# A change to a kernel

A Trainium2 kernel in raw Bass. Each change is traced through the code before it is run; then its result is given, and at the end why.

## The inputs

From the reference program:

~~~python
D_MODEL = 1024
BATCH = 1
SEQ = 256
DEPTH = 1
N_MIXERS = 2
MLSTM_HEADS = 4
MLSTM_DK = 128
MLSTM_DV = D_MODEL // MLSTM_HEADS
MLSTM_CHUNK = 128
QK_WIDTH = MLSTM_HEADS * MLSTM_DK
V_WIDTH = MLSTM_HEADS * MLSTM_DV
N_GATE_COLS = 4 * MLSTM_HEADS
MLSTM_IN_WIDTH = 2 * QK_WIDTH + 2 * V_WIDTH + N_GATE_COLS
FORGET_BIAS = 3.0
POOL_WINDOWS = (2, 4, 8, 16)
POOL_GROUPS = len(POOL_WINDOWS)
POOL_GROUP_WIDTH = D_MODEL // POOL_GROUPS
D_FF = 4 * D_MODEL
PLE_DIM = 256
N_MLSTM_LAYERS = (DEPTH + N_MIXERS - 1) // N_MIXERS
N_POOL_LAYERS = DEPTH // N_MIXERS
EPS = 1e-6
CHUNK = 64
Q_BLOCK = 128
FOX_HEADS = 8
FOX_HEAD_DIM = 64
FOX_WIDTH = FOX_HEADS * FOX_HEAD_DIM
RWKV_HEADS = 8
RWKV_HEAD_DIM = 64
RWKV_WIDTH = RWKV_HEADS * RWKV_HEAD_DIM
W_LORA = 64
A_LORA = 64
G_LORA = 128
GN_EPS = 64e-5
PEER_HEADS = 8
PEER_N_KEYS = 128
PEER_N_EXPERTS = PEER_N_KEYS * PEER_N_KEYS
PEER_HALF = 128
PEER_TOPK = 16
PEER_TOKEN_BLOCK = 128
DN_ALPHA = (2 * DEPTH) ** 0.25
LN_EPS = 1e-5
def setup_inputs(seed=0):
    out = dict(first_inputs(seed))
    for name, value in second_inputs(seed + 1).items():
        if name != "x":
            out[name + "_2"] = value
    return out
def setup_inputs(seed=0):
    import zlib
    import numpy as np
    out = dict(_drawn_inputs(seed))
    spreads = {}
    factors = {'norm_ple': 5.877,
     'ple_gate_b': 26.945,
     'fox_f_bias_2': 38.144,
     'rwkv_w2_2': 8.0,
     'rwkv_k_k_2': 37.732,
     'rwkv_k_a_2': 3.901,
     'rwkv_ln_g_2': 4.872,
     'rwkv_ln_b_2': 33.527,
     'ln1_b_2': 3.963,
     'ln2_b_2': 5.682}
    for name, (base, spread) in spreads.items():
        noise = np.random.default_rng([zlib.crc32(name.encode()), seed]).standard_normal(out[name].shape)
        drawn = base * np.exp(spread * noise) if base else spread * noise
        out[name] = __import__('jax').numpy.asarray(drawn.astype(out[name].dtype))
    for name, factor in factors.items():
        out[name] = (out[name] * factor).astype(out[name].dtype)
    return out
~~~

## The kernel

This version passes the check below. Parts that the changes do not touch are left out, as marked.

~~~python
from contextlib import ExitStack
import concourse.bass as bass
from concourse import mybir
ALU = mybir.AluOpType
ACT = mybir.ActivationFunctionType
F32 = mybir.dt.float32
F32R = mybir.dt.float32r
BF16 = mybir.dt.bfloat16
U32 = mybir.dt.uint32
AX_X = mybir.AxisListType.X
P = 128
S = 256
NT = S // P
D = 1024
# ... lines 15 to 17 left out
GN_EPS = 64e-5
# ... lines 19 to 21 left out
RH, RN = 8, 64
CH_T = 64
NCH = S // CH_T
NPAIR = RH // 2
RW_CHUNKS = (3 * RH * RN + 64 + 64 + 128) // P
DECAY = 0.6065306597126334
NEG = -1.0e30
BLK = 16
PH, NK, TOPK = 8, 128, 16
# ... lines 31 to 36 left out
FIRST = {}
_at = 0
for _name, _n in COUNTS:
    FIRST[_name] = _at
    _at += _n
N_ITEMS = _at
RING = 4
# ... lines 44 to 52 left out
INVERSE = [
# ... lines 54 to 63 left out
def evacuated(upto, adds):
    return sum(r[3] == adds for r in INVERSE[:upto + 1])
def bass_blocks(nc, weights, x_in, p_in, vec_in, rows_in, gate_w_in, lora_in, mb_in, fb_in, out):
    with ExitStack() as ctx:
        base = 16512
        slab = ctx.enter_context(nc.sbuf_tensor("slab", [P, 53208], F32))
        def at(name, shape, dt, offset):
            return nc.alloc_sbuf_tensor_at(name, shape, dt, offset=base + offset)
# ... lines 72 to 75 left out
        WH = at("WH", [P, RING, D], F32R, 40960)
        WL = at("WL", [P, RING, D], F32R, 57344)
# ... lines 78 to 80 left out
        ident = at("ident", [P, P], F32, C0 + 1024)
# ... lines 82 to 88 left out
        eps_c = at("eps_c", [P, 4], F32, C0 + 7296)
        A0 = 81664
        M0 = A0 + 114688
        mask_m = at("mask_m", [P, 2, 2, S], F32, M0)
        fpt = at("fpt", [P, 2, 384], F32, M0)
# ... lines 94 to 100 stand in the diff
        XS = at("XS", [P, NT, D], F32, A0)
        qkT = at("qkT", [P, 2 * MH, S], F32, A0 + 8192)
        v1 = at("v1", [P, NT, MH, MDV + 1], F32, A0 + 16384)
        og = at("og", [P, NT, D], F32, A0 + 24640)
        hacc = at("hacc", [P, NT, D], F32, A0 + 32832)
# ... lines 106 to 121 left out
        SGP = at("SGP", [P, NT, D], F32, A0 + 88064)
# ... lines 123 to 126 left out
        SG = at("SG", [P, NT, 2 * D], F32, A0 + 8192)
        YFH = at("YFH", [P, 4, S], F32R, A0 + 24576)
        YFL = at("YFL", [P, 4, S], F32R, A0 + 28672)
        YRH = at("YRH", [P, 4, S], F32R, A0 + 32768)
        YRL = at("YRL", [P, 4, S], F32R, A0 + 36864)
# ... lines 132 to 137 left out
        BK = at("BK", [P, NPAIR, NCH, 2, CH_T], F32, A0 + 40960)
        CR = at("CR", [P, NPAIR, NCH, 2, CH_T], F32, A0 + 49152)
        PK = at("PK", [P, NCH, 2, NPAIR, P], F32, A0 + 57344)
        BKT = at("BKT", [P, NCH, NPAIR, P], F32, A0 + 73728)
        UV = at("UV", [P, NCH, NPAIR, P], F32, A0 + 81920)
        SH = at("SH", [P, RW_CHUNKS, S], F32, A0 + 90112)
        Z = at("Z", [P, RW_CHUNKS, S + 1], F32, A0 + 57344)
        T = [at(f"T{k}", [P, 4, S], F32, A0 + 57344 + 4096 * k) for k in range(8)]
        GG = at("GG", [P, 4, S], F32, A0 + 104448)
# ... lines 147 to 157 stand in the diff
        S2T = at("S2T", [P, NPAIR, P], F32, A0 + 102400)
        LG1 = at("LG1", [P, D], F32, A0 + 24576)
        LB1 = at("LB1", [P, D], F32, A0 + 28672)
        HS = at("HS", [P, NK, S], F32, A0)
# ... lines 162 to 182 left out
        LG2 = at("LG2", [P, D], F32, 16384)
        LB2 = at("LB2", [P, D], F32, 20480)
        PS = ctx.enter_context(nc.psum_tensor("PS", [P, 8, 512], F32))
        sems = {}
        def sem(name):
            if name not in sems:
                sems[name] = ctx.enter_context(nc.semaphore(name))
            return sems[name]
        w_landed = [sem(f"w_landed{i}") for i in range(RING)]
        w_hi, w_lo, w_used = sem("w_hi"), sem("w_lo"), sem("w_used")
        def col(name, c):
            k = VEC[name] + c
            return vec[:, k:k + 1]
        def plain(ap):
            return ap.bitcast(F32)
        ALL = {}
        def after(name, n=1):
# ... lines 200 to 203 left out
        def _(sp):
# ... lines 205 to 208 left out
            with sp.Fori(1, N_ITEMS // RING) as i:
                for slot in range(RING):
                    n = i * RING
                    sp.wait_ge(w_lo, n + (slot + 1 - RING))
                    sp.dma_start(RAW[:, slot, :], weights[bass.ds(n + slot, 1)].rearrange("a p d -> p (a d)")).then_inc(w_landed[slot], 16)
            for n in range(full, N_ITEMS):
                sp.wait_ge(w_lo, n + 1 - RING)
                sp.dma_start(RAW[:, n % RING, :], weights[n]).then_inc(w_landed[n % RING], 16)
            for t in range(NT):
                sp.wait_ge(sem("y_ready"), t + 1)
# ... lines 219 to 221 left out
        def _(pool):
            made = sem("pool_made")
            count = [0]
            def link(ins):
                count[0] += 1
                ins.then_inc(made, 1)
                pool.wait_ge(made, count[0])
            def keep(view, pattern, base, cm, op, fill=0.0):
                link(nc.gpsimd.affine_select(out=view, in_=view, compare_op=op, fill=fill, base=base,
                                             pattern=pattern, channel_multiplier=cm))
# ... lines 232 to 243 left out
            keep(mask_f[:, :], [[-1, S]], P, 1, ALU.is_ge, NEG)
            link(nc.gpsimd.memset(mask_r[:, :], 1.0))
            for half in range(2):
                v = mask_r[64 * half:64 * half + 64, :]
                keep(v[:, 0:64], [[1, 64]], -1, -1, ALU.is_ge)
                keep(v[:, 64:128], [[1, 64]], 0, -1, ALU.is_ge)
            link(nc.gpsimd.memset(blk_ones[:, :], 0.0))
# ... lines 251 to 262 stand in the diff
                nc.gpsimd.tensor_tensor(WL[:, slot, :], RAW[:, slot, :], plain(WH[:, slot, :]),
                                        ALU.subtract).then_inc(w_lo, 1)
            full = (N_ITEMS // RING) * RING
            with pool.Fori(0, N_ITEMS // RING) as i:
# ... lines 267 to 271 left out
        def _(act):
            A = nc.scalar.activation
            feed_at = [0]
            def split_high(n, slot, used=None):
                act.wait_ge(w_landed[slot], landed_value(n))
                if used is not None:
                    act.wait_ge(w_used, used)
                nc.scalar.copy(WH[:, slot, :], RAW[:, slot, :]).then_inc(w_hi, 1)
            def landed_value(n):
                return 16 * (n // RING + 1)
            def feed(last):
                while feed_at[0] <= min(last + RING - 1, N_ITEMS - 1):
                    n = feed_at[0]
                    split_high(n, n % RING, n + 1 - RING if n >= RING else None)
                    feed_at[0] += 1
            def used(n):
                feed(n)
                act.wait_ge(w_used, n + 1)
# ... lines 290 to 295 left out
            act.dma_start(nfin[:, :], rows_in[0:1, :].broadcast_to([P, D])).then_inc(sem("nfin_landed"), 16)
            def root(r, src, dst, msem):
                act.wait_ge(sem("ms_ready"), msem)
                A(dst, src, ACT.Sqrt).then_inc(sem("sq_ready"), 1)
            def sumsq(r, h_sem, h_val):
                act.wait_ge(sem(h_sem), h_val)
                for t in range(NT):
                    A(XS[:, t, :], H[:, t, :], ACT.Square, accum_out=ST[:, 2 * r + t:2 * r + t + 1]).then_inc(
                        sem("ss_ready"), 1)
            def evac_high(r, gain):
                for c in range(KC):
                    act.wait_ge(sem("tr_ready"), 4 * r + c // 2 + 1)
                    src = PS[:, 4 + c // 2, (c % 2) * S:(c % 2 + 1) * S]
                    A(XH[:, c, :], src, ACT.Copy, scale=col(gain, c) if gain else 1.0).then_inc(sem("xh_ready"), 1)
# ... lines 310 to 312 left out
            nc.scalar.copy(FWH[:, :, :], gw[:, :, 16:24]).then_inc(sem("gwh_ready"), 1)
# ... lines 314 to 388 left out
            A(fr[:, 1, :], fr[:, 0, :], ACT.Abs).then_inc(sem("f_act"), 1)
            act.wait_ge(sem("f_act"), 1)
            A(fr[:, 1, :], fr[:, 1, :], ACT.Exp, scale=-1.0).then_inc(sem("f_act"), 1)
            act.wait_ge(sem("f_act"), 2)
            A(fr[:, 1, :], fr[:, 1, :], ACT.Ln, bias=eps_c[0:FH, 0:1]).then_inc(sem("f_act"), 1)
# ... lines 394 to 401 left out
            nc.scalar.copy(GG[:, :, :].rearrange("p c s -> p (c s)"), PS[:, 0:2, :].rearrange("p b n -> p (b n)")).then_inc(
# ... lines 403 to 407 left out
            A(T[2][:, :, :], T[2][:, :, :], ACT.Exp, scale=-DECAY).then_inc(sem("gdec_ready"), 1)
# ... lines 409 to 425 left out
            def f_pt(h):
# ... lines 427 to 429 left out
                nc.scalar.copy(fpt[:, h % 2, :], PS[:, 6 + h % 2, 0:384]).then_inc(sem("fpt_ready"), 1)
# ... lines 431 to 436 left out
            nc.scalar.copy(YFH[:, :, :].rearrange("p c s -> p (c s)"), PS[:, 0:2, :].rearrange("p b n -> p (b n)")).then_inc(
                sem("yfh_ready"), 1)
            act.wait_ge(sem("bkt_mm"), 1)
            nc.scalar.copy(BKT[:, :, :, :].rearrange("p c q n -> p (c q n)"),
                           PS[:, 0:4, :].rearrange("p b n -> p (b n)")).then_inc(sem("bkt_ready"), 1)
# ... lines 442 to 464 stand in the diff
            act.dma_start(LB1[:, :], rows_in[3:4, :].broadcast_to([P, D])).then_inc(sem("ln1_landed"), 16)
            evac_high(T_MERGED, None)
            feed(FIRST["w_o"] + 7)
            def layer_norm(k, h_val, ms_val):
                act.wait_ge(sem("h_ready"), h_val)
                for t in range(NT):
                    A(XS[:, t, :], H[:, t, :], ACT.Copy, accum_out=ST[:, 80 + 2 * k + t:81 + 2 * k + t]).then_inc(
                        sem("sum_ready"), 1)
                for t in range(NT):
                    act.wait_ge(sem("xc_ready"), 2 * k + t + 1)
# ... lines 475 to 481 stand in the diff
                nc.scalar.copy(QH[:, m, :], PS[:, 4 + m % 4, 0:S]).then_inc(sem("qh_ready"), 1)
            used(FIRST["keys"] + 1)
            for t in range(NT):
                nc.scalar.copy(SC[:, t, :, :].rearrange("p l k -> p (l k)"),
                               PS[:, 4 * t:4 * t + 4, :].rearrange("p b n -> p (b n)")).then_inc(sem("u_bank_free"), 1)
            U0 = FIRST["u"]
            feed(U0 - 1 + 1)
            assert feed_at[0] == U0 + RING
            def u_evac(i, half, static):
                act.wait_ge(w_used, U0 + 4 * i + 2 * half + 2)
# ... lines 492 to 499 left out
            def split_high_dyn(first, rel, c):
                slot = (first + c) % RING
                act.wait_ge(w_landed[slot], 16 * ((first + c) // RING + 1) + 4 * (rel - c))
                act.wait_ge(w_used, rel + (first + 1 - RING))
                nc.scalar.copy(WH[:, slot, :], RAW[:, slot, :]).then_inc(w_hi, 1)
# ... lines 505 to 507 left out
            A(be[:, :, :, :], be[:, :, :, :], ACT.Exp).then_inc(sem("bexp_ready"), 1)
# ... lines 509 to 512 left out
            nc.scalar.copy(GT[:, :], PS[:, 3, 0:S]).then_inc(sem("ijgT_ready"), 1)
# ... lines 514 to 516 left out
            act.wait_ge(w_used, FIRST["v_table"])
            act.dma_start(LG2[:, :], rows_in[4:5, :].broadcast_to([P, D])).then_inc(sem("ln2_landed"), 16)
            act.dma_start(LB2[:, :], rows_in[5:6, :].broadcast_to([P, D])).then_inc(sem("ln2_landed"), 16)
            V0 = FIRST["v_table"]
            def c_high(j, slot, first=False):
                if not first:
                    act.wait_ge(w_used, j + (V0 + 1 - RING))
# ... lines 524 to 534 left out
            act.wait_ge(sem("gated"), 2 * S // 8)
            for c in range(4):
                c_high(NK // 2 + c, c)
            with act.Fori(NK // 8, NK // 4 - 1) as i:
# ... lines 539 to 545 stand in the diff
            tp = nc.tensor.transpose
            def transposes(r, src, name, value):
                if value is not None:
                    pe.wait_ge(sem(name), value)
                for c in range(KC):
                    for t in range(NT):
                        last = tp(PS[:, 4 + c // 2, (c % 2) * S + t * P:(c % 2) * S + (t + 1) * P],
# ... lines 553 to 555 left out
            def split(pairs, dst, start, stop):
                for k, (a, b) in enumerate(pairs):
                    last = mm(dst, a, b, start=start and k == 0, stop=stop and k == len(pairs) - 1)
                return last
            def form_a(first, groups, per_group, xh, xl, bank=lambda g: 2 * (g % 2), free=None, seed=None, ready=None):
                n = first
                for g in range(groups):
                    if free:
                        free(g)
                    if seed:
                        seed(g)
                    for i in range(per_group):
                        if ready and g == 0:
                            ready(i)
                        pe.wait_ge(w_lo, n + 1)
                        for kk in range(2):
                            k = 2 * i + kk
                            wh = WH[:, n % RING, kk * 512:(kk + 1) * 512]
                            wl = WL[:, n % RING, kk * 512:(kk + 1) * 512]
                            for t in range(NT):
                                h, l = xh[:, k, t * P:(t + 1) * P], xl[:, k, t * P:(t + 1) * P]
                                last = split([(h, wh), (h, wl), (l, wh)], PS[:, bank(g) + t, :],
                                             k == 0 and not seed, k == 2 * per_group - 1)
                        last.then_inc(w_used, 1)
                        n += 1
            def form_b(first, count, place, free):
                for m in range(count):
                    n = first + m
                    free(m)
                    pe.wait_ge(w_lo, n + 1)
                    for k in range(KC):
                        wh, wl = WH[:, n % RING, k * P:(k + 1) * P], WL[:, n % RING, k * P:(k + 1) * P]
                        last = split([(wh, XH[:, k, :]), (wh, XL[:, k, :]), (wl, XH[:, k, :])], place(m),
                                     k == 0, k == KC - 1)
                    last.then_inc(w_used, 1)
            def wait(name, value):
                if value > 0:
                    pe.wait_ge(sem(name), value)
# ... lines 594 to 722 left out
            wait("bon_ready", 1)
            wait("gate_out", 4)
            def f_scores(h):
                b = 64 * (h % 2)
                wait("fmax_ready", h - 1)
                for t in range(NT):
                    n = (t + 1) * P
                    dst = PS[:, 4 + h % 2, t * P:t * P + n]
# ... lines 731 to 765 left out
            for c in range(NCH):
                for h2 in range(2):
                    b = 64 * h2
                    for q in range(NPAIR):
                        last = mm(PS[:, 2 * c + h2, q * P:(q + 1) * P],
                                  BK[b:b + 64, q, c, :, :].rearrange("p a t -> p (a t)"),
                                  CR[b:b + 64, q, c, :, :].rearrange("p a t -> p (a t)"), start=True, stop=True)
                    last.then_inc(sem("sc_mm"), 1)
            wait("vp_ready", 1)
            for c in range(NCH):
                for q in range(NPAIR):
                    last = tp(PS[:, 4 + c, q * P:(q + 1) * P], BK[:, q, c, :, :].rearrange("p a t -> p (a t)"),
# ... lines 778 to 818 stand in the diff
                    last = mm(PS[:, 3, q * P:(q + 1) * P], BKT[:, c, q, :], UV[:, c, q, :], start=True, stop=True)
                last.then_inc(sem("su_mm"), 1)
                wait("yt_ready", c)
                for q in range(NPAIR):
# ... lines 823 to 843 stand in the diff
            transposes(T_X2, H, "h_ready", 6)
            wait("xl_ready", 56)
            form_b(FIRST["peer_q"], LISTS, lambda m: PS[:, 4 + m % 4, 0:S], lambda m: wait("ql_ready", m - 3))
            wait("ql_ready", LISTS)
            for i in range(2):
                n = FIRST["keys"] + i
                pe.wait_ge(w_lo, n + 1)
                for j in range(LISTS // 2):
                    l = i * (LISTS // 2) + j
                    wh, wl = WH[:, n % RING, j * NK:(j + 1) * NK], WL[:, n % RING, j * NK:(j + 1) * NK]
# ... lines 854 to 857 left out
                last.then_inc(w_used, 1)
# ... lines 859 to 870 left out
            def u_body(i, phase=None, first=False):
                for c in range(4):
# ... lines 873 to 875 left out
                    pe.wait_ge(w_lo, 4 * i + (U0 + c + 1))
                    for k in range(KC):
                        wh, wl = WH[:, slot, k * P:(k + 1) * P], WL[:, slot, k * P:(k + 1) * P]
                        last = split([(wh, XH[:, k, :]), (wh, XL[:, k, :]), (wl, XH[:, k, :])],
                                     PS[:, c // 2, (c % 2) * S:(c % 2 + 1) * S], k == 0, k == KC - 1)
                    last.then_inc(w_used, 1)
# ... lines 882 to 920 left out
        def _(dve):
# ... lines 922 to 924 left out
            def link(ins):
                steps[0] += 1
                ins.then_inc(step, 1)
                dve.wait_ge(step, steps[0])
            def wait(name, value):
                if value > 0:
                    dve.wait_ge(sem(name), value)
            def used(n):
                dve.wait_ge(w_used, n + 1)
            def mean_eps(dst, src, scale, eps):
                V.tensor_scalar(dst, src, scale, eps, ALU.mult, ALU.add).then_inc(sem("ms_ready"), 1)
# ... lines 936 to 1094 left out
            for g in range(2):
                used(FIRST["ple"] + g)
                k = slice(g * 512, (g + 1) * 512)
                for t in range(NT):
                    ins = V.tensor_tensor(XS[:, t, k], PS[:, 2 * g + t, :], SGP[:, t, k], ALU.mult)
# ... lines 1100 to 1102 left out
            last.then_inc(sem("h_ready"), 1)
# ... lines 1104 to 1108 left out
            last.then_inc(sem("h_ready"), 1)
# ... lines 1110 to 1112 left out
            for m in range(RW_CHUNKS):
                wait("b2_out", m + 1)
                link(V.tensor_tensor(T[4][:, m % 4, :], Z[:, m, 0:S], Z[:, m, 1:S + 1], ALU.subtract))
                V.scalar_tensor_tensor(SH[:, m, :], T[4][:, m % 4, :], col("mu", m), Z[:, m, 1:S + 1], ALU.mult,
                                       ALU.add).then_inc(sem("sh_ready"), 1)
# ... lines 1118 to 1125 left out
            V.tensor_scalar(fr[:, 0, :], PS[0:FH, 2, 0:S], fbias[:, 0:1], None, ALU.add).then_inc(sem("fr_ready"), 1)
            wait("sh_ready", RW_CHUNKS)
            for c in range(4):
                ins = V.tensor_scalar(T[6][:, c, :], SH[:, 4 + c, :], col("k_k", c), None, ALU.mult)
            link(ins)
            V.tensor_tensor(T[7][:, :, :], T[6][:, :, :], T[6][:, :, :], ALU.mult).then_inc(sem("kksq_ready"), 1)
# ... lines 1132 to 1136 left out
            flat = lambda x: x.rearrange("p c s -> p (c s)")
            link(V.tensor_tensor_scan(flat(T[5][:, :, :]), resets[:, :], flat(T[4][:, :, :]), 0.0, ALU.mult, ALU.add))
            V.tensor_tensor(T[2][:, :, :], T[5][:, :, :], T[4][:, :, :], ALU.subtract).then_inc(sem("lg_ready"), 2)
# ... lines 1140 to 1145 left out
            for c in range(4):
                ins = V.tensor_scalar(T[5][:, c, :], T[3][:, c, :], 1.0, col("k_a", c), ALU.subtract, ALU.mult)
            link(ins)
            link(V.scalar_tensor_tensor(T[5][:, :, :], T[5][:, :, :], 1.0, SH[:, 4:8, :], ALU.add, ALU.mult))
            wait("sq_ready", 6)
            link(V.reciprocal(T[7][:, :, :], T[7][:, :, :]))
            V.tensor_tensor(T[6][:, :, :], T[6][:, :, :], T[7][:, :, :], ALU.mult).then_inc(sem("nk_ready"), 1)
            wait("nk_ready", 1)
            link(V.tensor_tensor(T[7][:, :, :], SH[:, 0:4, :], T[5][:, :, :], ALU.mult))
            for c in range(4):
                last = V.tensor_scalar(T[7][:, c, :], T[7][:, c, :], col("r_k", c), None, ALU.mult)
            last.then_inc(sem("bonp_ready"), 1)
# ... lines 1158 to 1171 stand in the diff
                s0 = 64 + 8 * (h % 2)
                V.tensor_tensor_reduce(out=fp[:, h % 2, 0:P], in0=PS[:, 4 + h % 2, 0:P], in1=mask_f[:, P:S], scale=1.0,
                                       scalar=3.0 * NEG, op0=ALU.add, op1=ALU.max, accum_out=ST[:, s0:s0 + 1])
                link(V.tensor_tensor_reduce(out=fp[:, h % 2, P:384], in0=PS[:, 4 + h % 2, P:384], in1=mask_f[:, :],
                                            scale=1.0, scalar=3.0 * NEG, op0=ALU.add, op1=ALU.max,
# ... lines 1177 to 1187 left out
            for h in range(FH):
                if h + 1 < FH:
                    f_max(h + 1)
                f_norm(h)
# ... lines 1192 to 1227 stand in the diff
                    link(V.tensor_tensor(S2T[:, :, :], S2[:, :, :], src, ALU.add))
                    src = S2T[:, :, :]
                    wait("y_mm", c + 1)
                for q in range(NPAIR):
                    last = V.scalar_tensor_tensor(S2[:, q, :], src[:, q, :], GL[:, q, c:c + 1], blk_ones[:, :],
# ... lines 1233 to 1260 stand in the diff
                used(FIRST["p_rwkv"] + 2 * g + 1)
                k = slice(g * 512, (g + 1) * 512)
                for t in range(NT):
                    ins = V.tensor_tensor(flat(T[3][:, 2 * t:2 * t + 2, :]), PS[:, 2 * g + t, :],
                                          SG[:, t, D + g * 512:D + (g + 1) * 512], ALU.mult)
                link(ins)
                for t in range(NT):
                    last = V.tensor_tensor(XS[:, t, k], XS[:, t, k], flat(T[3][:, 2 * t:2 * t + 2, :]), ALU.add)
                last.then_inc(sem("xs_ready"), 1)
            low_half(T_MERGED, None)
            add_to_h(FIRST["w_o"], 4, DN_ALPHA).then_inc(sem("h_ready"), 1)
            def layer_norm(k, gain, shift, landed, root_val, ready):
                for t in range(NT):
                    wait("sum_ready", 2 * k + t + 1)
                    m = ST[:, 80 + 2 * k + t:81 + 2 * k + t]
                    link(V.tensor_scalar(m, m, 1.0 / D, None, ALU.mult))
                    V.tensor_scalar(H[:, t, :], H[:, t, :], m, None, ALU.subtract).then_inc(sem("xc_ready"), 1)
                wait("var_ready", 2 * k + 2)
                r = ST[:, 96 + 2 * k:98 + 2 * k]
                mean_eps(r, ST[:, 88 + 2 * k:90 + 2 * k], 1.0 / D, LN_EPS)
                wait("sq_ready", root_val)
                link(V.reciprocal(r, r))
                wait(landed, 32)
                for t in range(NT):
                    link(V.scalar_tensor_tensor(H[:, t, :], H[:, t, :], r[:, t:t + 1], gain[:, :], ALU.mult, ALU.mult))
# ... lines 1286 to 1292 stand in the diff
                V.tensor_tensor(QL[:, m, :], PS[:, 4 + m % 4, 0:S], plain(QH[:, m, :]), ALU.subtract).then_inc(
                    sem("ql_ready"), 1)
            wait("u_bank_free", NT)
            for t in range(NT):
                def best(values, top, index, lists, n):
                    for r in range(2):
                        for l in range(lists):
                            ins = V.max(top(l)[:, 8 * r:8 * r + 8], values(l))
                        link(ins)
                        for l in range(lists):
                            ins = V.max_index(index(l)[:, 8 * r:8 * r + 8], top(l)[:, 8 * r:8 * r + 8], values(l))
                        link(ins)
                        if r == 0:
                            for l in range(lists):
                                ins = V.match_replace(values(l), top(l)[:, 0:8], values(l), -3.0e38)
# ... lines 1308 to 1343 left out
            def one_hots(phase, i, c, first=False):
                half = iota_f[:, phase * (NK // 2):(phase + 1) * (NK // 2)]
# ... lines 1346 to 1361 left out
            def c_low(j, c):
                dve.wait_ge(sem("ch_ready"), j + 1)
                hs = HS[:, j, :] if isinstance(j, int) else HS[:, bass.ds(j, 1), :].rearrange("p a s -> p (a s)")
                V.tensor_tensor(CL[:, c, :], hs, plain(CH[:, c, :]), ALU.subtract).then_inc(sem("cl_ready"), 1)
# ... lines 1366 to 1390 left out
                    c_low(4 * i + c, c)
            used(N_ITEMS - 1)
            for t in range(NT):
# ... lines 1394 to 1400 stand in the diff
    from concourse.bass_utils import run_bass_kernel_spmd
    a = {k: np.asarray(v) for k, v in inputs.items()}
    def form_a(w):
        k, n = w.shape
        return w.reshape(k // 256, 2, P, n // 512, 512).transpose(3, 0, 2, 1, 4).reshape(-1, P, D)
# ... lines 1406 to 1456 left out
~~~

## The check

Each version is built for the chip and then run in the instruction-level simulator with its race detector on. The run must end, and the outputs must be finite and agree with the reference within bounds. A version can fail by a data race, a semaphore race, a deadlock, NaN or inf, wrong values, a read of memory that it has not written, or a refusal by the build. The simulator fills memory that was never written with NaN and refuses most reads of bytes that still belong to an earlier tile.

## Change 1, to the kernel above

~~~diff
--- before.py
+++ after.py
@@ -94,7 +94,7 @@
         mask_f = at("mask_f", [P, S], F32, M0 + 4096)
         mask_r = at("mask_r", [P, P], F32, M0 + 5120)
         blk_ones = at("blk_ones", [P, P], F32, M0 + 5632)
-        blk16 = at("blk16", [64, 64], F32, M0 + 6144)
+        blk16 = at("blk16", [P, 64], F32, M0 + 6144)
         resets = at("resets", [P, D], BF16, M0 + 6400)
         sel4 = at("sel4", [MH, MH, P], F32, M0 + 8448)
         sel8 = at("sel8", [FH, FH, P], F32, M0 + 10496)
@@ -147,11 +147,13 @@
         BON = at("BON", [P, 4, S], F32, A0 + 108544)
         GL = at("GL", [P, NPAIR, NCH], F32, C0 + 7328)
         LT = at("LT", [P, 2, S], F32, A0 + 112640)
-        MINV = at("MINV", [64, NCH, 8, 64], F32, A0)
-        I0 = {"T0": 8192, "P0": 12288, "P1": 16384, "T1": 20480}
-        inv = {k: at("inv_" + k, [64, 16, 64], F32, v) for k, v in I0.items()}
-        inv["NO"] = at("inv_NO", [64, 16, 64], F32, A0 + 40960)
-        ZS = at("ZS", [64, 512], F32, A0 + 45056)
+        MINV = at("MINV", [P, NCH, NPAIR, P], F32, A0)
+        INV_AT = [{"T0": 8192, "P0": 12288, "P1": 16384, "T1": 20480, "NO": A0 + 32768},
+                  {"T0": A0 + 90112, "P0": A0 + 94208, "P1": A0 + 98304, "T1": A0 + 40960, "NO": A0 + 36864}]
+        inv = [{k: at(f"inv_{k}_{half}", [P, 8, P], F32, v) for k, v in INV_AT[half].items()} for half in range(2)]
+        for half in range(2):
+            inv[half]["X"] = MINV[:, 2 * half:2 * half + 2, :, :].rearrange("p c q n -> p (c q) n")
+        ZS = at("ZS", [P, NPAIR, RN], F32, A0 + 45056)
         S2 = at("S2", [P, NPAIR, P], F32, A0 + 47104)
         YT = at("YT", [P, 4, S], F32, A0 + 90112)
         YC = at("YC", [P, 4, S], F32, A0 + 94208)
@@ -251,12 +253,15 @@
             link(nc.gpsimd.memset(blk_ones[0:64, 0:64], 1.0))
             link(nc.gpsimd.memset(blk_ones[64:128, 64:128], 1.0))
             link(nc.gpsimd.memset(blk16[:, :], 1.0))
-            keep(blk16[:, :], [[-BLK, 64 // BLK], [0, BLK]], 0, 1, ALU.is_ge)
-            keep(blk16[:, :], [[BLK, 64 // BLK], [0, BLK]], BLK - 1, -1, ALU.is_ge)
+            for half in range(2):
+                v = blk16[64 * half:64 * half + 64, :]
+                keep(v, [[-BLK, 64 // BLK], [0, BLK]], 0, 1, ALU.is_ge)
+                keep(v, [[BLK, 64 // BLK], [0, BLK]], BLK - 1, -1, ALU.is_ge)
             link(nc.gpsimd.memset(resets[:, :], 1.0))
             link(nc.gpsimd.memset(resets[:, :].rearrange("p (c t) -> p c t", t=CH_T)[:, :, 0:1], 0.0))
             link(nc.gpsimd.iota(iota_f[:, :], [[1, P]], base=0, channel_multiplier=0,
                                 allow_small_or_imprecise_dtypes=True))
+            link(nc.gpsimd.memset(eps_c[:, 1:2], GN_EPS))
             nc.gpsimd.memset(eps_c[:, 0:1], 1.0).then_inc(sem("consts_ready"), 1)
             def split_low(n, slot):
                 pool.wait_ge(w_hi, n + 1)
@@ -442,23 +447,37 @@
             act.wait_ge(sem("uv_mm"), 1)
             nc.scalar.copy(UV[:, :, :, :].rearrange("p c q n -> p (c q n)"),
                            PS[:, 4:8, :].rearrange("p b n -> p (b n)")).then_inc(sem("uv_ready"), 1)
-            for half in range(2):
-                for k, (_, _, dst, adds, _) in enumerate(INVERSE):
-                    if adds:
-                        continue
-                    act.wait_ge(sem("inv_mm"), half * len(INVERSE) + k + 1)
-                    b = 2 * (k % 4)
-                    nc.scalar.copy(inv[dst][:, :, :].rearrange("p u n -> p (u n)"),
-                                   PS[0:64, b:b + 2, :].rearrange("p b n -> p (b n)")).then_inc(sem("inv_copied"), 1)
+            for k, (_, _, dst, adds, _) in enumerate(INVERSE):
+                if adds:
+                    continue
+                for half in range(2):
+                    act.wait_ge(sem(f"inv_mm{half}"), k + 1)
+                    b = 4 * half + 2 * (k % 2)
+                    nc.scalar.copy(inv[half][dst][:, :, :].rearrange("p u n -> p (u n)"),
+                                   PS[:, b:b + 2, :].rearrange("p b n -> p (b n)")).then_inc(
+                                       sem(f"inv_copied{half}"), 1)
+            feed(FIRST["p_fox"])
             for c in range(NCH):
                 act.wait_ge(sem("u_mm"), c + 1)
-                nc.scalar.copy(UV[0:64, c, :, :].rearrange("p q n -> p (q n)"), PS[0:64, 1, :]).then_inc(sem("u_ready"), 1)
+                for h2 in range(2):
+                    rows = slice(64 * h2, 64 * h2 + 64)
+                    last = nc.scalar.copy(UV[rows, c, :, rows], PS[rows, 1, 0:S].rearrange("p (q n) -> p q n", n=RN))
+                last.then_inc(sem("u_ready"), 1)
+                feed(FIRST["p_fox"] + c)
                 act.wait_ge(sem("y_mm"), c + 1)
                 nc.scalar.copy(YT[:, :, c * CH_T:(c + 1) * CH_T],
                                PS[:, 2, 0:S].rearrange("p (q t) -> p q t", q=NPAIR)).then_inc(sem("yt_ready"), 1)
-            root(0, T[2][:, :, :], T[2][:, :, :], 7)
-            act.wait_ge(sem("yr_ready"), 1)
-            nc.scalar.copy(YRH[:, :, :], YC[:, :, :]).then_inc(sem("yrh_ready"), 1)
+            for b in range(2):
+                act.wait_ge(sem("gn_mm"), 3 + b)
+                var = T[2][:, 2 * b:2 * b + 2, :].rearrange("p c s -> p (c s)")
+                A(var, PS[:, 6 + b, :], ACT.Ln, bias=eps_c[:, 1:2], scale=1.0 / RN).then_inc(sem("gn_act"), 1)
+            act.wait_ge(sem("gn_act"), 2)
+            for b in range(2):
+                var = T[2][:, 2 * b:2 * b + 2, :]
+                A(var, var, ACT.Exp, scale=-0.5).then_inc(sem("rstd_ready"), 1)
+            for b in range(2):
+                act.wait_ge(sem("yr_ready"), b + 1)
+                nc.scalar.copy(YRH[:, 2 * b:2 * b + 2, :], YC[:, 2 * b:2 * b + 2, :]).then_inc(sem("yrh_ready"), 1)
             feed(FIRST["p_rwkv"] + 3)
             act.wait_ge(w_used, FIRST["p_rwkv"])
             act.dma_start(LG1[:, :], rows_in[2:3, :].broadcast_to([P, D])).then_inc(sem("ln1_landed"), 16)
@@ -475,7 +494,7 @@
                     A(XS[:, t, :], H[:, t, :], ACT.Square, accum_out=ST[:, 88 + 2 * k + t:89 + 2 * k + t]).then_inc(
                         sem("var_ready"), 1)
                 root(0, ST[:, 96 + 2 * k:98 + 2 * k], ST[:, 96 + 2 * k:98 + 2 * k], ms_val)
-            layer_norm(0, 5, 8)
+            layer_norm(0, 5, 7)
             evac_high(T_X2, None)
             for m in range(LISTS):
                 used(FIRST["peer_q"] + m)
@@ -539,7 +558,7 @@
                 for c in range(4):
                     split_high_dyn(V0, 4 * i + RING + c, c)
                     c_high(4 * i + RING + c, c)
-            layer_norm(1, 7, 9)
+            layer_norm(1, 7, 8)
         @block.tensor
         def _(pe):
             mm = nc.tensor.matmul
@@ -778,41 +797,50 @@
                               ident[:, :])
             last.then_inc(sem("uv_mm"), 1)
             wait("uv_ready", 1)
+            for k, (a, b, dst, adds, need) in enumerate(INVERSE):
+                for half in range(2):
+                    if k == 0:
+                        wait("inv_in", half + 1)
+                    upto = max(need, k - 2)
+                    wait(f"inv_added{half}", evacuated(upto, True))
+                    wait(f"inv_copied{half}", evacuated(upto, False))
+                    bank = 4 * half + 2 * (k % 2)
+                    for u in range(8):
+                        dst = PS[:, bank + u // 4, (u % 4) * P:(u % 4 + 1) * P]
+                        left = inv[half][a][:, u, :]
+                        if b == "I":
+                            last = tp(dst, left, ident[:, :])
+                        else:
+                            last = mm(dst, left, inv[half][b][:, u, :], start=True, stop=True)
+                    last.then_inc(sem(f"inv_mm{half}"), 1)
             for half in range(2):
-                wait("inv_in", half + 1)
-                adds0 = half * evacuated(len(INVERSE) - 1, True)
-                copies0 = half * evacuated(len(INVERSE) - 1, False)
-                for k, (a, b, dst, adds, need) in enumerate(INVERSE):
-                    upto = max(need, k - 4)
-                    wait("inv_added", adds0 + evacuated(upto, True))
-                    wait("inv_copied", copies0 + evacuated(upto, False))
-                    X = MINV[:, 2 * half:2 * half + 2, :, :].rearrange("p c u n -> p (c u) n")
-                    bank = 2 * (k % 4)
-                    for u in range(16):
-                        dst = PS[0:64, bank + u // 8, (u % 8) * 64:(u % 8 + 1) * 64]
-                        left = X[:, u, :] if a == "X" else inv[a][:, u, :]
-                        if b == "I":
-                            last = tp(dst, left, ident[0:64, 0:64])
-                        else:
-                            last = mm(dst, left, X[:, u, :] if b == "X" else inv[b][:, u, :], start=True, stop=True)
-                    last.then_inc(sem("inv_mm"), 1)
-            wait("inv_added", 2 * evacuated(len(INVERSE) - 1, True))
+                wait(f"inv_added{half}", evacuated(len(INVERSE) - 1, True))
+            def fox_part(c, t):
+                n = FIRST["p_fox"] + c
+                pe.wait_ge(w_lo, n + 1)
+                for kk in range(2):
+                    k = 2 * (c % 2) + kk
+                    wh = WH[:, n % RING, kk * 512:(kk + 1) * 512]
+                    wl = WL[:, n % RING, kk * 512:(kk + 1) * 512]
+                    h, l = YFH[:, k, t * P:(t + 1) * P], YFL[:, k, t * P:(t + 1) * P]
+                    last = split([(h, wh), (h, wl), (l, wh)], PS[:, 4 + 2 * (c // 2) + t, :], k == 0, k == 3)
+                if t:
+                    last.then_inc(w_used, 1)
             for c in range(NCH):
                 wait("s_ready", c)
                 for q in range(NPAIR):
-                    if c:
-                        mm(PS[0:64, 0, q * P:(q + 1) * P], CR[:, q, c, 0, :], S2[:, q, :], start=True, stop=True)
                     for h2 in range(2):
-                        last = mm(PS[0:64, 0, q * P + 64 * h2:q * P + 64 * h2 + 64], PK[:, c, h2, q, 0:64],
-                                  UV[:, c, q, 64 * h2:64 * h2 + 64], start=(c == 0), stop=True,
+                        rows = slice(64 * h2, 64 * h2 + 64)
+                        dst = PS[rows, 0, q * 64:(q + 1) * 64]
+                        if c:
+                            mm(dst, CR[:, q, c, 0, :], S2[:, q, rows], start=True, stop=True)
+                        last = mm(dst, PK[:, c, h2, q, 0:64], UV[:, c, q, rows], start=(c == 0), stop=True,
                                   skip_group_check=True)
                 last.then_inc(sem("z_mm"), 1)
+                fox_part(c, 0)
                 wait("zs_ready", c + 1)
                 for q in range(NPAIR):
-                    for h2 in range(2):
-                        k = q * P + 64 * h2
-                        last = mm(PS[0:64, 1, k:k + 64], MINV[:, c, h2 * NPAIR + q, :], ZS[:, k:k + 64], start=True,
-                                  stop=True)
+                    last = mm(PS[:, 1, q * 64:(q + 1) * 64], MINV[:, c, q, :], ZS[:, q, :], start=True, stop=True)
                 last.then_inc(sem("u_mm"), 1)
                 wait("u_ready", c + 1)
                 for q in range(NPAIR):
@@ -823,21 +851,21 @@
                     if c:
                         mm(PS[:, 2, q * 64:(q + 1) * 64], S2[:, q, :], CR[:, q, c, 1, :], start=True, stop=True)
                     for h2 in range(2):
-                        last = mm(PS[64 * h2:64 * h2 + 64, 2, q * 64:(q + 1) * 64], UV[:, c, q, 64 * h2:64 * h2 + 64],
-                                  PK[:, c, h2, q, 64:128], start=(c == 0), stop=True,
-                                  skip_group_check=True)
+                        rows = slice(64 * h2, 64 * h2 + 64)
+                        last = mm(PS[rows, 2, q * 64:(q + 1) * 64], UV[:, c, q, rows], PK[:, c, h2, q, 64:128],
+                                  start=(c == 0), stop=True, skip_group_check=True)
                 last.then_inc(sem("y_mm"), 1)
+                fox_part(c, 1)
             wait("yt_ready", NCH)
             for b in range(2):
-                last = mm(PS[:, 4 + b, :], blk_ones[:, :], YT[:, 2 * b:2 * b + 2, :], start=True, stop=True)
-            last.then_inc(sem("gn_mm"), 1)
-            wait("ysq_ready", 1)
+                wait("pf_out", b + 1)
+                mm(PS[:, 4 + b, :], blk_ones[:, :], YT[:, 2 * b:2 * b + 2, :], start=True, stop=True).then_inc(
+                    sem("gn_mm"), 1)
             for b in range(2):
-                last = mm(PS[:, 6 + b, :], blk_ones[:, :], T[0][:, 2 * b:2 * b + 2, :], start=True, stop=True)
-            last.then_inc(sem("gn_mm"), 1)
-            form_a(FIRST["p_fox"], 2, 2, YFH, YFL)
-            wait("yrl_ready", 1)
-            form_a(FIRST["p_rwkv"], 2, 2, YRH, YRL, free=lambda g: wait("pf_out", g + 1))
+                wait("ysq_ready", b + 1)
+                mm(PS[:, 6 + b, :], blk_ones[:, :], T[0][:, 2 * b:2 * b + 2, :], start=True, stop=True).then_inc(
+                    sem("gn_mm"), 1)
+            form_a(FIRST["p_rwkv"], 2, 2, YRH, YRL, ready=lambda i: wait("yrl_ready", i + 1))
             transposes(T_MERGED, XS, "xs_ready", 10)
             wait("xl_ready", 48)
             form_a(FIRST["w_o"], 2, 4, XH, XL)
@@ -1158,14 +1186,20 @@
             link(V.tensor_tensor(T[4][:, :, :], T[6][:, :, :], T[3][:, :, :], ALU.mult))
             chunked = lambda x: x.rearrange("p c (n t) -> p (c n) t", t=CH_T)
             part = lambda x, k: x[:, :, :, k, :].rearrange("p q c t -> p (q c) t")
-            V.tensor_tensor(part(BK, 0), chunked(T[4][:, :, :]), chunked(T[1][:, :, :]), ALU.mult)
-            V.tensor_tensor(part(BK, 1), chunked(T[5][:, :, :]), chunked(T[1][:, :, :]), ALU.mult)
+            for h2 in range(2):
+                rows = slice(64 * h2, 64 * h2 + 64)
+                for k, src in ((h2, T[4]), (1 - h2, T[5])):
+                    V.tensor_tensor(part(BK[rows], k), chunked(src[rows]), chunked(T[1][rows]), ALU.mult)
             V.tensor_tensor(part(CR, 0), chunked(T[6][:, :, :]), chunked(T[2][:, :, :]), ALU.mult)
             V.tensor_tensor(part(CR, 1), chunked(SH[:, 0:4, :]), chunked(T[0][:, :, :]), ALU.mult).then_inc(
                 sem("bk_ready"), 1)
             wait("bon_mm", 1)
             V.tensor_tensor(flat(BON[:, :, :]), PS[:, 6:8, :].rearrange("p b n -> p (b n)"), flat(SH[:, 8:12, :]),
                             ALU.mult).then_inc(sem("bon_ready"), 1)
+            wait("bon_ready", 1)
+            for c in range(4):
+                ins = V.tensor_scalar(BON[:, c, :], BON[:, c, :], col("ln_b", c), None, ALU.add)
+            link(ins)
             def f_max(h):
                 wait("fs_mm", h + 1)
                 wait("fpt_mm", h - 1)
@@ -1192,36 +1226,53 @@
             wait("yfh_ready", 1)
             V.tensor_tensor(flat(YFL[:, :, :]), PS[:, 0:2, :].rearrange("p b n -> p (b n)"),
                             flat(plain(YFH[:, :, :])), ALU.subtract).then_inc(sem("yfl_ready"), 1)
+            V.memset(MINV[:, :, :, :], 0.0)
+            for half in range(2):
+                V.memset(inv[half]["P0"][:, :, :], 0.0)
+                ins = V.memset(inv[half]["NO"][:, :, :], 0.0)
+            link(ins)
             for c in range(NCH):
                 for h2 in range(2):
                     wait("sc_mm", 2 * c + h2 + 1)
                     last = V.tensor_tensor(PK[:, c, h2, :, :], PS[:, 2 * c + h2, :].rearrange("p (q n) -> p q n", n=P),
                                            mask_r[:, :].unsqueeze(1).broadcast_to([P, NPAIR, P]), ALU.mult)
             link(last)
-            V.memset(part(BK, 0), 0.0)
-            V.tensor_copy(part(BK, 1), chunked(SH[:, 8:12, :])).then_inc(sem("vp_ready"), 1)
+            for h2 in range(2):
+                rows = slice(64 * h2, 64 * h2 + 64)
+                V.memset(part(BK[rows], h2), 0.0)
+                last = V.tensor_copy(part(BK[rows], 1 - h2), chunked(SH[rows, 8:12, :]))
+            last.then_inc(sem("vp_ready"), 1)
             wait("uv_mm", 1)
             for half in range(2):
-                cs = slice(2 * half, 2 * half + 2)
-                A_ = PK[0:64, cs, :, :, 0:64].rearrange("p c a q n -> p (c a q) n")
-                X = MINV[:, cs, :, :].rearrange("p c u n -> p (c u) n")
-                bc = lambda m: m.unsqueeze(1).broadcast_to([64, 16, 64])
-                link(V.scalar_tensor_tensor(inv["P0"][:, :, :], A_, -1.0, bc(blk16[:, :]), ALU.mult, ALU.mult))
-                V.scalar_tensor_tensor(inv["NO"][:, :, :], A_, -1.0, inv["P0"][:, :, :], ALU.mult, ALU.subtract)
-                V.tensor_tensor(X, inv["P0"][:, :, :], bc(ident[0:64, 0:64]), ALU.add).then_inc(sem("inv_in"), 1)
-                wait("inv_in", half + 1)
-                for k, (_, _, dst, adds, _) in enumerate(INVERSE):
-                    if not adds:
-                        continue
-                    wait("inv_mm", half * len(INVERSE) + k + 1)
-                    b = 2 * (k % 4)
-                    V.tensor_tensor(X.rearrange("p u n -> p (u n)"), X.rearrange("p u n -> p (u n)"),
-                                    PS[0:64, b:b + 2, :].rearrange("p b n -> p (b n)"), ALU.add).then_inc(
-                        sem("inv_added"), 1)
-                    wait("inv_added", half * evacuated(len(INVERSE) - 1, True) + evacuated(k, True))
+                I = inv[half]
+                blocks = [(c, slice(NPAIR * c, NPAIR * c + NPAIR), h2, slice(64 * h2, 64 * h2 + 64))
+                          for c in range(2) for h2 in range(2)]
+                A_ = lambda c, h2, r: PK[r, 2 * half + c, h2, :, 0:64]
+                for c, q, h2, r in blocks:
+                    diag = blk16[r, :].unsqueeze(1).broadcast_to([64, NPAIR, 64])
+                    ins = V.scalar_tensor_tensor(I["P0"][r, q, r], A_(c, h2, r), -1.0, diag, ALU.mult, ALU.mult)
+                link(ins)
+                for c, q, h2, r in blocks:
+                    V.scalar_tensor_tensor(I["NO"][r, q, r], A_(c, h2, r), -1.0, I["P0"][r, q, r], ALU.mult,
+                                           ALU.subtract)
+                for c, q, h2, r in blocks:
+                    eye = ident[r, r].unsqueeze(1).broadcast_to([64, NPAIR, 64])
+                    last = V.tensor_tensor(I["X"][r, q, r], I["P0"][r, q, r], eye, ALU.add)
+                last.then_inc(sem("inv_in"), 1)
+            wait("inv_in", 2)
+            for k, (_, _, dst, adds, _) in enumerate(INVERSE):
+                if not adds:
+                    continue
+                for half in range(2):
+                    wait(f"inv_mm{half}", k + 1)
+                    b = 4 * half + 2 * (k % 2)
+                    X = inv[half]["X"].rearrange("p u n -> p (u n)")
+                    wait(f"inv_added{half}", evacuated(k - 1, True))
+                    V.tensor_tensor(X, X, PS[:, b:b + 2, :].rearrange("p b n -> p (b n)"), ALU.add).then_inc(
+                        sem(f"inv_added{half}"), 1)
             for c in range(NCH):
                 wait("z_mm", c + 1)
-                V.tensor_scalar(ZS[:, :], PS[0:64, 0, :], -1.0, None, ALU.mult).then_inc(sem("zs_ready"), 1)
+                V.tensor_scalar(ZS[:, :, :].rearrange("p q n -> p (q n)"), PS[:, 0, 0:S], -1.0, None, ALU.mult).then_inc(sem("zs_ready"), 1)
                 wait("su_mm", c + 1)
                 src = PS[:, 3, :].rearrange("p (q n) -> p q n", n=P)
                 if c:
@@ -1233,28 +1284,30 @@
                                                   ALU.mult, ALU.mult)
                 last.then_inc(sem("s_ready"), 1)
                 wait("s_ready", c + 1)
-            wait("gn_mm", 1)
-            link(V.scalar_tensor_tensor(flat(YC[:, :, :]), PS[:, 4:6, :].rearrange("p b n -> p (b n)"), -1.0 / RN,
-                                        flat(YT[:, :, :]), ALU.mult, ALU.add))
-            V.tensor_tensor(T[0][:, :, :], YC[:, :, :], YC[:, :, :], ALU.mult).then_inc(sem("ysq_ready"), 1)
-            wait("gn_mm", 2)
-            mean_eps(flat(T[2][:, :, :]), PS[:, 6:8, :].rearrange("p b n -> p (b n)"), 1.0 / RN, GN_EPS)
-            wait("sq_ready", 7)
-            link(V.reciprocal(T[2][:, :, :], T[2][:, :, :]))
-            link(V.tensor_tensor(YC[:, :, :], YC[:, :, :], T[2][:, :, :], ALU.mult))
-            for c in range(4):
-                ins = V.tensor_scalar(YC[:, c, :], YC[:, c, :], col("ln_g", c), col("ln_b", c), ALU.mult, ALU.add)
-            link(ins)
-            link(V.tensor_tensor(YC[:, :, :], YC[:, :, :], BON[:, :, :], ALU.add))
-            V.tensor_tensor(YC[:, :, :], YC[:, :, :], GG[:, :, :], ALU.mult).then_inc(sem("yr_ready"), 1)
-            wait("yrh_ready", 1)
-            V.tensor_tensor(YRL[:, :, :], YC[:, :, :], plain(YRH[:, :, :]), ALU.subtract).then_inc(sem("yrl_ready"), 1)
-            for g in range(2):
-                used(FIRST["p_fox"] + 2 * g + 1)
-                k = slice(g * 512, (g + 1) * 512)
-                for t in range(NT):
-                    last = V.tensor_tensor(XS[:, t, k], PS[:, 2 * g + t, :], SG[:, t, k], ALU.mult)
-                last.then_inc(sem("pf_out"), 1)
+                if c % 2:
+                    g = c // 2
+                    used(FIRST["p_fox"] + c)
+                    k = slice(g * 512, (g + 1) * 512)
+                    for t in range(NT):
+                        last = V.tensor_tensor(XS[:, t, k], PS[:, 4 + 2 * g + t, :], SG[:, t, k], ALU.mult)
+                    last.then_inc(sem("pf_out"), 1)
+            two = lambda x, b: flat(x[:, 2 * b:2 * b + 2, :])
+            for b in range(2):
+                wait("gn_mm", b + 1)
+                link(V.scalar_tensor_tensor(two(YC, b), PS[:, 4 + b, :], -1.0 / RN, two(YT, b), ALU.mult, ALU.add))
+                V.tensor_tensor(two(T[0], b), two(YC, b), two(YC, b), ALU.mult).then_inc(sem("ysq_ready"), 1)
+            for b in range(2):
+                wait("rstd_ready", b + 1)
+                link(V.tensor_tensor(two(YC, b), two(YC, b), two(T[2], b), ALU.mult))
+                for c in (2 * b, 2 * b + 1):
+                    ins = V.scalar_tensor_tensor(YC[:, c, :], YC[:, c, :], col("ln_g", c), BON[:, c, :], ALU.mult,
+                                                 ALU.add)
+                link(ins)
+                V.tensor_tensor(two(YC, b), two(YC, b), two(GG, b), ALU.mult).then_inc(sem("yr_ready"), 1)
+            for b in range(2):
+                wait("yrh_ready", b + 1)
+                V.tensor_tensor(two(YRL, b), two(YC, b), two(plain(YRH), b), ALU.subtract).then_inc(
+                    sem("yrl_ready"), 1)
             wait("pf_out", 2)
             for g in range(2):
                 wait("xs_ready", 8 + g)
@@ -1286,7 +1339,7 @@
                     ins = V.tensor_tensor(H[:, t, :], H[:, t, :], shift[:, :], ALU.add)
                     if ready == "y_ready" or t == NT - 1:
                         ins.then_inc(sem(ready), 1)
-            layer_norm(0, LG1, LB1, "ln1_landed", 8, "h_ready")
+            layer_norm(0, LG1, LB1, "ln1_landed", 7, "h_ready")
             low_half(T_X2, None)
             for m in range(LISTS):
                 wait("qh_ready", m + 1)
@@ -1394,7 +1447,7 @@
                 last = V.scalar_tensor_tensor(H[:, t, :], H[:, t, :], DN_ALPHA,
                                               PS[:, 2 * t:2 * t + 2, :].rearrange("p b n -> p (b n)"), ALU.mult, ALU.add)
             last.then_inc(sem("h_ready"), 1)
-            layer_norm(1, LG2, LB2, "ln2_landed", 9, "y_ready")
+            layer_norm(1, LG2, LB2, "ln2_landed", 8, "y_ready")
 def kernel(**inputs):
     import numpy as np
     import concourse.bacc as bacc
~~~

### Trace

1. Hunks in order.
- Layout: `blk16` becomes [P,64]. `MINV` becomes [P,4,4,128] at A0. Two scratch sets `inv[half]` are laid out, with `X` a view of `MINV`. `ZS` becomes [P,4,64].
- Pool: `blk16` masks per 64-row half; memset of `eps_c[:,1:2]`.
- ACT: inverse copies from banks 4*half+2*(k%2); `UV` copied per row half; `feed` inside the chunk loop; Ln/Exp replace the root; `YRH` in two parts.
- ACT and DVE `layer_norm` values go from 8, 9 to 7, 8.
- PE: interleaved inverse; `fox_part` in the chunk loop on banks 4 to 7; z matmuls per row half, fewer and larger u matmuls; `gn_mm` now counts to 4.
- DVE: `BK` halves swapped by head; `BON` takes `ln_b`; memsets of `MINV`, `P0`, `NO`; block inverse inputs; `XS` written inside the chunk loop; norm tail per half.

2. Sizes. `blk16` stays 256 B per partition at M0+6144, ending at 6400 where `resets` begins. `MINV` is 4·4·128·4 = 8192 B at A0, so chunk c holds bytes 2048c to 2048c+2048. Each `inv` tile is 8·128·4 = 4096 B. Half 0 takes 8192 to 24576 and A0+32768. Half 1 takes A0+90112, +94208, +98304, +40960 and +36864. `ZS` is 1024 B at A0+45056, just past half 1's `T1`, which ends there, and below `S2` at A0+47104. No overlap inside the set.

3. Does half 1's scratch destroy `SH` or `BK` too early? `P0` at A0+94208 is `SH[:,4:8]`, whose printed readers (`T[6]`, `T[5]`) are earlier. `P1` at A0+98304 is `SH[:,8:12]`, read by the `vp_ready` copy; ACT writes `P1` only after `inv_mm1`, behind `inv_in` on the same DVE queue. `T1` covers `BK`'s first half, which PE last reads for `uv_mm`; ACT has waited on `uv_mm` by then. Closed by those waits.

4. Head swap. For h2=1, `k, src in ((h2, T[4]), (1 - h2, T[5]))` puts the T[4] scores in rows 64 to 127, so A for that head is on the rows `A_` reads. Both row halves of `mask_r` were built alike. `UV` gets zeros in rows 64h2.. of its head's columns, and ACT fills `UV[rows, c, :, rows]` there. Consistent. SBUF operands of these DVE ops start on the same quadrant.

5. Inverse order. PE step k waits `upto = max(need, k - 2)`, matching the two bank pairs per half (k%2). k=0 and 1 use fresh pairs; k=2 waits for the evacuation of step 0. Bank 4 is later reused by `fox_part`, after both `inv_added` totals. DVE at k waits `evacuated(k-1, True)`, its own earlier adds. The entries of `INVERSE` are left out. The off-diagonal blocks of `MINV`, `P0` and `NO` are zeroed by memset and linked, so the 128-row products read written zeros.

6. z matmuls, c=0: the start flag is set per (q,h2) on `PS[rows,0,...]`, disjoint columns and overwritten whole. For c=1, `mm(CR, S2)` starts and the PK product accumulates immediately, before another start in that quadrant. Per the Trainium skill's PSUM page a start clears bits and not data, so finished groups survive. `ZS` reads columns 0:256, all written.

7. Can the feeds deadlock? `feed(FIRST["p_fox"])` splits up to p_fox+3, needing `w_used` at p_fox. In trip c, `feed(p_fox + c)` splits item p_fox+c+3 and needs `w_used` = p_fox+c; that is satisfied by `fox_part(c-1, 1)`, which follows `y_mm` of trip c-1. At c=0 it is already met; at c=3 it needs item p_fox+2, done in trip 2. No cycle.

8. `fox_part` banks: c=0,1 accumulate in 4 and 5, c=2,3 in 6 and 7; the start is at k==0 and other PE work between uses banks 0 to 3. DVE reads after `used(FIRST["p_fox"] + c)`. `gn_mm` writes bank 4+b after `pf_out` b+1. No bank conflict.

9. Where does DVE put that product? `XS[:, t, k]` with `XS = at("XS", [P, NT, D], F32, A0)`, the very address of `MINV`. Run c=1, g=0, k=0:512.
- t=0 writes bytes A0+0 to A0+2048: `MINV[:,0]`, finished with.
- t=1 writes bytes A0+4096 to A0+6144: exactly `MINV[:,2,:,:]`.
In trip c=2 PE runs `mm(PS[:, 1, ...], MINV[:, c, q, :], ZS[:, q, :])`, reading that block. Is it still needed, or copied elsewhere? The inverse adds into `X`, a view of `MINV`, and no other copy is printed. The old code wrote `XS` only after the chunk loop.

10. Is it a race or ordered? The `XS` writes precede trip 2's `zs_ready` write on the DVE queue, and ScalarE/VectorE queues are strict FIFO in the Trainium skill's PSUM page. PE waits `zs_ready` at 3 before reading. So on every schedule PE deterministically multiplies by gated fox output instead of the chunk-2 inverse. For c=3, `MINV[:,3]` at 6144 is overwritten only by g=1, t=1 after its last use, so only chunk 2's solve is hit directly. Chunk 3 inherits the bad state through `S2`.

11. Effect: U of tokens 128 to 191 is wrong, then `YT`, the state and tokens 192 to 255. The overwritten bytes are finite products, so no NaN source appears; the group normalisation also bounds the result. The damage reaches `YC`, `YRH`, `XS` and the output.

12. Remaining places. Ln over `PS/RN + eps_c[:,1]` then Exp with scale -0.5 gives the reciprocal root; `gn_act` at 2 separates them. `rstd_ready`, `yr_ready`, `yrh_ready` and `yrl_ready` each count 1, 2 in order. `BON` waits its own `bon_ready`. One root fewer explains 7 and 8. `form_a` with `ready` waits per k pair in g=0, enough for both groups. `T[0]` and `T[2]` lie on `PK`, whose reads end with `y_mm` 4, before `yt_ready` 4.

13. Weighing: synchronisation closes everywhere followed, and the sole fault found is certain: `XS` for t=1 lands on live `MINV` chunk 2, in an ordered way. The forecast is a run that ends with finite but wrong outputs for the second half of the sequence.

Verdict before the run: it gives wrong values (chance of passing: 4 in 100).

### Result

The version read memory that it had not written, or went out of bounds.

~~~text
RuntimeError: Attempt to read data for sbuf tensor MINV_131 (id: 89) accessed memory that's potentially conflicting with
  - XS_75 (line 71, 
~~~

## Trying a fix

Step 9 found this: the cut message names MINV_131 as read and XS_75 as conflicting, and line 71 opens its allocation entry. `XS` g must follow the last reads of `MINV` chunks g and g+2. Waiting for trip g+2's `su_mm` supplies that without moving a buffer.

~~~diff
--- before.py
+++ after.py
@@ -1285,7 +1285,7 @@
                 last.then_inc(sem("s_ready"), 1)
                 wait("s_ready", c + 1)
-                if c % 2:
-                    g = c // 2
-                    used(FIRST["p_fox"] + c)
+                if c >= 2:
+                    g = c - 2
+                    used(FIRST["p_fox"] + 2 * g + 1)
                     k = slice(g * 512, (g + 1) * 512)
                     for t in range(NT):
~~~

At c=2 `su_mm` has reached 3, so PE has finished with chunks 0 and 2; at c=3 it has reached 4, covering chunks 1 and 3. `pf_out` still reaches 2 before `gn_mm` reuses banks 4 to 7. Items p_fox+1 and p_fox+3 complete without depending on these writes. The remaining risk is another fault in the large rewrite, especially in the left-out layout or the `INVERSE` entries. Chance of passing: 87 in 100.

The patched version passed the check.

The run confirms that the patched version passes the check; it was not run on a chip. The patch cures the fault: at c=2, DVE has waited for `su_mm` at 3, which follows PE's last read of `MINV[:,2]`. It gives up evacuating group 0 in trip 1. The t=0 part is delayed more than needed, since `MINV[:,0]` was already dead there; by the printed waits, moving only t=1, with the `pf_out` increment after it, would also do, but that was not run. Two sentences written before this run need correction. `gn_mm` reuses bank 4 after `pf_out` 1 alone, which is enough because that bank belongs to group 0; only bank 5 and the later banks 6 and 7 come after `pf_out` 2. Item p_fox+3 does come after the group 0 writes, since `fox_part(3, 1)` needs trip 3's `zs_ready`, which stands behind them on the DVE queue; there is no cycle, because the group 0 writes wait for `su_mm` at 3 and item p_fox+1, and PE reaches both without anything from trip 3.

## Why change 1 failed

The rule that decides the case is the check's: the simulator refuses most reads of bytes that still belong to an earlier tile, and this matmul's read of `MINV` is one it refuses. Before the change, `XS` received the fox product only after the chunk loop, when every `MINV` read was done.

A chip would be harmed as well: by the code's addresses and waits, PE would multiply by gated fox output instead of the chunk-2 inverse. That is not run.

The trace in hindsight. Steps 9 and 10 found the cause, and their numbers recount correctly. Step 13 then went wrong in naming the result: "a run that ends with finite but wrong outputs". It assumed that the simulator would let PE read through the alias once `zs_ready` had fixed the order.

The stated check says otherwise. `XS` and `MINV` are separate `at` tensors, so the bytes pass to `XS` at the DVE write, and the later read under the name `MINV` is refused. Ordering rules out a race but does not make the read legal.

Step 9 had what the forecast needed: last writer `XS`, next reader `MINV`. The wrong values of step 11 were never reached in this run and describe only what the chip would likely compute. The pass of the patched version shows no second fault that the check detects.

To carry over. When a write is moved earlier into a loop, list every tensor placed on the same bytes and its last read. If a live tensor is later read under its own name, and the write and the read are ordered, forecast for most reads the checker's refusal of another tile's data before any wrong values.
